# A change to a kernel

A Trainium2 kernel in Tile. Each change is traced through the code before it is run; then its result is given, and at the end why.

## The inputs

From the reference program:

~~~python
D_MODEL = 1024
BATCH = 1
SEQ = 1024
DEPTH = 1
POOL_GROUPS = 4
POOL_WINDOWS = (2, 4, 8, 16)
POOL_GROUP_W = 128
POOL_W = POOL_GROUPS * POOL_GROUP_W
POOL_OUT_GROUP_W = D_MODEL // POOL_GROUPS
ATTN_HEADS = 16
HEAD_DIM = 64
ATTN_W = ATTN_HEADS * HEAD_DIM
Q_BLOCK = 128
N_BRANCH = 2
IN_W = POOL_W + 3 * ATTN_W + ATTN_HEADS + N_BRANCH * D_MODEL
PEER_HEADS = 8
N_KEYS = 128
N_EXPERTS = N_KEYS * N_KEYS
PEER_HALF = 128
PEER_KEY_DIM = 2 * PEER_HALF
PEER_TOPK = 16
TOK_CHUNK = 128
N_MOD = 6
EPS = 1e-6
NEG_INF = -1e30
kernel_name = "hybrid_pool_fox_peer_adaln_block"
_drawn_inputs = setup_inputs
def setup_inputs(seed: int = 0) -> dict:
    key = jax.random.key(seed)
    ks = jax.random.split(key, 20)
    nrm = jax.random.normal
    d = D_MODEL
    x = nrm(ks[0], (BATCH, SEQ, d), jnp.float32)
    c = nrm(ks[1], (BATCH, d), jnp.float32)
    w_mod = nrm(ks[2], (DEPTH, d, N_MOD * d), jnp.float32) * (0.5 * d ** -0.5)
    b_mod = nrm(ks[3], (DEPTH, N_MOD * d), jnp.float32) * 0.02
    norm1_g = 1.0 + 0.02 * nrm(ks[4], (DEPTH, d), jnp.float32)
    w_in = nrm(ks[5], (DEPTH, d, IN_W), jnp.float32) * d ** -0.5
    b_f = jax.random.uniform(ks[6], (DEPTH, ATTN_HEADS), jnp.float32, 1.0, 4.0)
    w_pool = nrm(ks[7], (DEPTH, POOL_GROUPS, POOL_GROUP_W, POOL_OUT_GROUP_W), jnp.float32) * POOL_GROUP_W ** -0.5
    pool_scale = 1.0 + 0.02 * nrm(ks[8], (DEPTH, d), jnp.float32)
    w_out = nrm(ks[9], (DEPTH, d, d), jnp.float32) * d ** -0.5
    norm2_g = 1.0 + 0.02 * nrm(ks[10], (DEPTH, d), jnp.float32)
    peer_w_query = nrm(ks[11], (DEPTH, d, PEER_HEADS * PEER_KEY_DIM), jnp.float32) * d ** -0.5
    peer_sub_keys = nrm(ks[12], (DEPTH, PEER_HEADS, 2, N_KEYS, PEER_HALF), jnp.float32) * PEER_HALF ** -0.5
    peer_u = nrm(ks[13], (DEPTH, N_EXPERTS, d), jnp.float32) * d ** -0.5
    peer_v = nrm(ks[14], (DEPTH, N_EXPERTS, d), jnp.float32) * PEER_HEADS ** -0.5
    final_g = 1.0 + 0.02 * nrm(ks[15], (d,), jnp.float32)
    return {"x": x, "c": c, "w_mod": w_mod, "b_mod": b_mod, "norm1_g": norm1_g,
            "w_in": w_in, "b_f": b_f, "w_pool": w_pool, "pool_scale": pool_scale,
            "w_out": w_out, "norm2_g": norm2_g, "peer_w_query": peer_w_query,
            "peer_sub_keys": peer_sub_keys, "peer_u": peer_u, "peer_v": peer_v,
            "final_g": final_g}
def setup_inputs(seed=0):
    import zlib
    import numpy as np
    out = dict(_drawn_inputs(seed))
    spreads = {}
    factors = {'norm1_g': 5.014, 'pool_scale': 19.243, 'norm2_g': 31.448, 'final_g': 7.76}
    for name, (base, spread) in spreads.items():
        noise = np.random.default_rng([zlib.crc32(name.encode()), seed]).standard_normal(out[name].shape)
        drawn = base * np.exp(spread * noise) if base else spread * noise
        out[name] = __import__('jax').numpy.asarray(drawn.astype(out[name].dtype))
    for name, factor in factors.items():
        out[name] = (out[name] * factor).astype(out[name].dtype)
    return out
~~~

## The kernel

This version passes the check below. Parts that the changes do not touch are left out, as marked.

~~~python
from contextlib import ExitStack
import concourse.bass as bass
import concourse.tile as tile
from concourse import mybir
from concourse._compat import with_exitstack
F = mybir.dt.float32
R = mybir.dt.float32r
BF = mybir.dt.bfloat16
I32 = mybir.dt.int32
U32 = mybir.dt.uint32
AF = mybir.ActivationFunctionType
OP = mybir.AluOpType
AX = mybir.AxisListType
S = 1024
D = 1024
NCH = 8
HEADS = 16
PH = 8
TOPK = 16
WINDOWS = (2, 4, 8, 16)
EPS = 1e-6
NEG = -1e30
PHASES = ((0, 256), (256, 512), (768, 256))
DT0, DT1 = 1, 6
ND = (DT1 - DT0) * 128
NH = ND // 2
NC16 = ND // 16
GBUFS = 5
GSTEP = 1.46
CHW = 3.0
GC = 1.0
WX = (0, 0, 0)
RATES = (0.4, 1.2, 0.6)
WL = ((1, 4), (0, 1), (0, 1))
C_U, C_Q, C_K, C_V, C_F, C_GA, C_GB = 0, 4, 12, 20, 28, 29, 37
@with_exitstack
def block_kernel(ctx: ExitStack, tc: tile.TileContext, I, out, dbg=None):
    nc = tc.nc
    PS = bass.MemoryType.PSUM
    cst = ctx.enter_context(tc.tile_pool(name="cst", bufs=1))
    dram = ctx.enter_context(tc.tile_pool(name="dram", bufs=1, space=bass.MemoryType.DRAM))
    psum = ctx.enter_context(tc.tile_pool(name="psum", bufs=1, space=PS))
    sel = ctx.enter_context(tc.tile_pool(name="sel", bufs=1))
    gp = ctx.enter_context(tc.tile_pool(name="gp", bufs=1))
    W = {"i": 0, "m": 0}
    bg = {"todo": [], "credit": 0.0, "rate": 1.0}
    def tick(us):
        bg["credit"] += us * bg["rate"]
        while bg["todo"] and bg["credit"] > 0:
            cost = next(bg["todo"][0], None)
            if cost is None:
                bg["todo"].pop(0)
            else:
                bg["credit"] -= cost
        bg["credit"] = min(bg["credit"], 0.0)
    def drain(n=0):
        while len(bg["todo"]) > n:
            for _ in bg["todo"][0]:
                pass
            bg["todo"].pop(0)
    def z_tile(name="z"):
        return psum.tile([128, 512], F, name=name, tag="z", bufs=2)
    bank = {"n": 0, "free": True}
    def g_tile(name="G"):
        return psum.tile([128, 512], F, name=name, tag="G", bufs=1)
    def s_tile(name="s"):
        bank["n"] += 1
        if bank["free"] and bank["n"] % 3 == 0:
            return g_tile(name)
        return psum.tile([128, 512], F, name=name, tag="s", bufs=2)
    def pt_tile(name="pt"):
        return psum.tile([128, 512], F, name=name, tag="pt", bufs=2)
    def o_tile(name="o"):
        return psum.tile([128, 512], F, name=name, tag="o", bufs=1)
    ones = cst.tile([128, 128], F, name="ones")
    nc.vector.memset(ones, 1.0)
    ident = cst.tile([128, 128], F, name="ident")
    nc.gpsimd.affine_select(ident, ones, pattern=[[-1, 128]], compare_op=OP.is_equal, fill=0.0,
                            base=0, channel_multiplier=1)
    identb = cst.tile([128, 128], BF, name="identb")
# ... lines 81 to 84 left out
    maskb = cst.tile([128, 128], BF, name="maskb")
    nc.vector.tensor_copy(maskb, ones)
    iota = cst.tile([128, 128], F, name="iota")
    nc.gpsimd.iota(iota, pattern=[[1, 128]], base=0, channel_multiplier=0,
                   allow_small_or_imprecise_dtypes=True)
    epsc = cst.tile([128, 1], F, name="epsc")
    nc.vector.memset(epsc, EPS)
    corr = cst.tile([128, 4, 16], F, name="corr")
# ... lines 93 to 96 left out
    g1c = cst.tile([128, 8], F, name="g1c")
    g2c = cst.tile([128, 8], F, name="g2c")
    psc = cst.tile([128, 8], F, name="psc")
    bfc = cst.tile([16, 1], F, name="bfc")
    bm = cst.tile([128, 48], F, name="bm")
    modc = cst.tile([128, 48], F, name="modc")
    mts = cst.tile([48, 128], F, name="mts")
    uhist = cst.tile([128, 4, 16], F, name="uhist")
    nc.vector.memset(uhist, 0.0)
    flast = cst.tile([16, 1], F, name="flast")
# ... lines 107 to 109 left out
    modr = dram.tile([48, 128], F, name="modr")
    Fd = dram.tile([16, 2, S], F, name="Fd")
    kdh, kdl, vdh, vdl = {}, {}, {}, {}
    x1d = [dram.tile([128, D], F, name=f"x1d{t}") for t in range(8)]
    h2d = [dram.tile([128, D], F, name=f"h2d{t}") for t in range(8)]
    h2dT = [dram.tile([128, 8, ND], F, name=f"h2dT{x}") for x in range(2)]
    Gd = dram.tile([16, 128, NC16, 128], F, name="Gd")
    idx = {}
    gate = {}
    pairT = {}
    sh1, sc1, gt1, sh2, sc2, gt2 = (modc[:, 8 * i:8 * i + 8] for i in range(6))
    rs8 = cst.tile([128, 8], F, name="rs8")
    def mod_cols(mp, cb, lo, hi, bias=True):
        for i in range(lo, hi):
            wm = mp.tile([128, D], F, name="wm", tag="wm", bufs=4)
            d = nc.sync.dma_start(wm, I["w_mod"][i * 128:(i + 1) * 128, :])
            if lo >= 16:
                tc.keep_in_program_order(d)
            nc.vector.scalar_tensor_tensor(wm, wm, 1.0, cb, op0=OP.mult, op1=OP.mult,
                                           accum_out=modc[:, i:i + 1])
        if bias:
            nc.vector.tensor_add(modc[:, lo:hi], modc[:, lo:hi], bm[:, lo:hi])
    def mod_first(mp, cb):
        m2 = modc[:, 0:16].rearrange("p (a k) -> p k a", a=2)
        b2 = bm[:, 0:16].rearrange("p (a k) -> p k a", a=2)
        for k in range(8):
            mod_cols(mp, cb, k, k + 1, False)
            mod_cols(mp, cb, 8 + k, 9 + k, False)
            nc.vector.tensor_add(m2[:, k], m2[:, k], b2[:, k])
            nc.vector.scalar_tensor_tensor(sc1[:, k:k + 1], sc1[:, k:k + 1], 1.0, g1c[:, k:k + 1],
                                           op0=OP.add, op1=OP.mult)
    def rstd_rest(mp):
        ss = cst.tile([128, 6], F, name="ssr")
        for i in range(6):
            xt = mp.tile([128, D], F, name="wm", tag="wm", bufs=4)
            nc.sync.dma_start(xt, I["x"][(i + 2) * 128:(i + 3) * 128, :])
            nc.scalar.activation(xt, xt, AF.Square, accum_out=ss[:, i:i + 1])
            yield 1.0
        nc.scalar.activation(ss, ss, AF.Sqrt, scale=1.0 / D, bias=epsc)
        nc.vector.reciprocal(rs8[:, 2:8], ss)
    def mod_rest(mp, cb):
        nc.sync.dma_start(g2c, I["norm2_g"])
        for i in range(16, 48):
            yield 2.0
            mod_cols(mp, cb, i, i + 1)
        nc.vector.scalar_tensor_tensor(sc2, sc2, 1.0, g2c, op0=OP.add, op1=OP.mult)
    def mod_rows():
        mt = pt_tile("mt")
        nc.tensor.transpose(mt[:48, :128], modc, ident)
        nc.scalar.activation(mts, mt[:48, :128], AF.Copy)
        nc.sync.dma_start(modr, mts)
    def mod_row(i):
        return modr[8 * i:8 * i + 8, :].rearrange("a b -> (a b)").partition_broadcast(128)
    def rms(src, kind):
        ss = cst.tile([128, 4], F, name="ss", tag="ss" + kind, bufs=2)
        for h in range(2):
            junk = s_tile("junk")
            nc.scalar.activation(junk, src[:, h * 512:h * 512 + 512], AF.Square, accum_out=ss[:, h:h + 1])
        nc.vector.tensor_add(ss[:, 2:3], ss[:, 0:1], ss[:, 1:2])
        nc.scalar.activation(ss[:, 3:4], ss[:, 2:3], AF.Sqrt, scale=1.0 / D, bias=epsc)
        nc.vector.reciprocal(ss[:, 3:4], ss[:, 3:4])
        return ss[:, 3:4]
    def mv(dst, src):
        fix = lambda a: a.bitcast(F) if a.dtype == R else a
        nc.sync.dma_start(fix(dst), fix(src))
    def split(hi, lo, src, eng_lo):
        nc.scalar.activation(hi, src, AF.Copy)
        eng_lo.tensor_tensor(lo, src, hi.bitcast(F), op=OP.subtract)
    wcount = [0, (1, 1)]
    def wl_eng():
        wcount[0] += 1
        on_dve, per = wcount[1]
        return nc.vector if wcount[0] % per < on_dve else nc.gpsimd
    def load_w(src, eng=None):
        wr = W["p"].tile([128, 8, 128], F, name="wr", tag="wr", bufs=2)
        nc.sync.dma_start(wr, src)
        W["i"] = (W["i"] + 1) % (W["n"] + W["m"])
        wp, n = (W["p"], W["n"]) if W["i"] < W["n"] else (W["x"], W["m"])
        wh = wp.tile([128, 8, 128], R, name="wh", tag="wh", bufs=n)
        wl = wp.tile([128, 8, 128], R, name="wl", tag="wl", bufs=n)
        split(wh, wl, wr, eng or wl_eng())
        return wh, wl
    def w_row(name):
        return W["p"].tile([128, 8, 128], F, name=name, tag="wr", bufs=2).rearrange("p a b -> p (a b)")
    def mm3(ps, ah, al, bh, bl, start, stop):
        nc.tensor.matmul(ps, ah, bh, start=start, stop=False)
        nc.tensor.matmul(ps, ah, bl, start=False, stop=False)
        nc.tensor.matmul(ps, al, bh, start=False, stop=stop)
    class Ph:
        pass
    def tpool(name, side):
        return tc.alloc_tile_pool(name=name, bufs=1, side=side, reuse_waits="tile")
    def head(p):
        c = Ph()
        c.p = p
        c.t0, c.n = PHASES[p]
        c.NQ, c.qb0 = c.n // 128, c.t0 // 128
        c.KL = c.t0 + c.n
        c.near = "right" if p % 2 == 0 else "left"
        c.far = "left" if p % 2 == 0 else "right"
        c.big = tpool(f"big{p}", c.near)
        c.pooled, c.res = {}, {}
        n = c.n
        def tile_(tag, bufs=1, dt=F, w=None):
            if tag == "full" and w is None:
                return tile_(tag, bufs, dt, n + 16)[:, :n]
            return c.big.tile([128, w or n], dt, name=tag, tag=tag, bufs=bufs)
        def p_tile(name):
            return c.big.tile([128, D], F, name=name, tag="P", bufs=4)
        c.tile, c.p_tile = tile_, p_tile
        c.xs = []
        for i in range(c.NQ):
            xt = p_tile("xt")
            nc.sync.dma_start(xt, I["x"][c.t0 + i * 128:c.t0 + (i + 1) * 128, :])
            rs = rs8[:, c.qb0 + i:c.qb0 + i + 1] if p else rms(xt, "a")
            nc.vector.tensor_scalar(xt, xt, rs, None, op0=OP.mult)
            c.xs.append(xt)
        return c
    def to_T(c, tiles, sc, sh, th, tl, src):
        wh, wl = load_w(src)
        z = z_tile()[:, :c.n]
        def mm(k):
            mm3(z, wh[:, k], wl[:, k], th[:, k], tl[:, k], k == 0, k == 7)
        for k in range(8):
# ... lines 234 to 236 left out
            full = c.tile("full", 3)
# ... lines 238 to 244 left out
    def head2(c):
        n, t0 = c.n, c.t0
        c.hTh = c.big.tile([128, 8, n], R, name="hTh", tag="A")
        c.hTl = c.big.tile([128, 8, n], R, name="hTl", tag="B")
        z = to_T(c, c.xs, sc1, sh1, c.hTh, c.hTl, I["w_in"][C_F])
        zf, e1 = (c.tile("full", 3)[:16] for _ in range(2))
        nc.scalar.activation(zf, z[:16], AF.Identity, bias=bfc)
        nc.scalar.activation(e1, zf, AF.Abs)
        nc.scalar.activation(e1, e1, AF.Exp, scale=-1.0)
        nc.scalar.activation(e1, e1, AF.Ln, bias=1.0)
        nc.vector.scalar_tensor_tensor(e1, zf, 0.0, e1, op0=OP.min, op1=OP.subtract)
        nc.vector.tensor_tensor_scan(zf, e1, e1, flast, op0=OP.add, op1=OP.bypass)
        nc.vector.tensor_copy(flast, zf[:, n - 1:n])
        nc.vector.tensor_scalar(e1, zf, -1.0, None, op0=OP.mult)
        fhl = c.big.tile([48, n], R, name="fhl", tag="fhl", bufs=1)
        fh, fl = fhl[0:16], fhl[32:48]
        split(fh, fl, e1, nc.vector)
        mv(Fd[:, 0, t0:t0 + n], fh)
        mv(Fd[:, 1, t0:t0 + n], fl)
        if dbg and "F" in dbg:
            nc.sync.dma_start(dbg["F"][:, t0:t0 + n], zf)
    def proj(c, src, xh, xl):
        wh, wl = load_w(src)
        z = z_tile()[:, :c.n]
        for k in range(8):
            mm3(z, wh[:, k], wl[:, k], xh[:, k], xl[:, k], k == 0, k == 7)
        tick(24 * c.n * 0.00043)
        return z
    def u_unit(c, j):
        g, n = j // 2, c.n
        if j % 2:
            return
        w = WINDOWS[g]
        z = proj(c, I["w_in"][C_U + g], c.hTh, c.hTl)
        u = c.p_tile("u")[:, :n + 16]
        nc.vector.tensor_copy(u[:, :16], uhist[:, g, :])
        nc.scalar.activation(u[:, 16:], z, AF.Copy)
        nc.vector.tensor_copy(uhist[:, g, :], u[:, n:n + 16])
        cur, step = u, 1
        while step < w:
            nx = c.tile("full", 3, w=n + 16)
            b0 = 2 * step - 1
            nc.vector.tensor_add(nx[:, b0:], cur[:, b0:], cur[:, b0 - step:n + 16 - step])
            cur, step = nx, step * 2
        if c.p == 0:
            nc.vector.tensor_mul(cur[:, 16:32], cur[:, 16:32], corr[:, g, :])
        pl = c.tile("full", 3)
        nc.vector.scalar_tensor_tensor(pl, cur[:, 16:], 1.0 / w, u[:, 16:], op0=OP.mult, op1=OP.subtract)
        ph = c.tile("plh", 1, R)
        plo = c.tile("pll", 1, R)
        split(ph, plo, pl, nc.vector)
        wr = w_row("wpr")[:, :256]
        nc.sync.dma_start(wr, I["w_pool"][g])
        wh = c.big.tile([128, 256], R, name="wph", tag="wph", bufs=1)
        wl = c.big.tile([128, 256], R, name="wpl", tag="wpl", bufs=1)
        split(wh, wl, wr, nc.gpsimd)
        c.pooled[g] = (ph, plo, wh, wl)
    def g_unit(c, j):
        n = c.n
        z = proj(c, I["w_in"][C_GA + j], c.hTh, c.hTl)
        sA = c.tile("sA", 1)
        nc.scalar.activation(sA, z, AF.Sigmoid)
        z2 = proj(c, I["w_in"][C_GB + j], c.hTh, c.hTl)
        sB = c.tile("sB", 1)
        nc.scalar.activation(sB, z2, AF.Sigmoid)
        ph, plo, wh, wl = c.pooled[j // 2]
        E = slice((j % 2) * 128, (j % 2) * 128 + 128)
        z3 = z_tile()[:, :n]
        mm3(z3, wh[:, E], wl[:, E], ph, plo, True, True)
        nc.vector.scalar_tensor_tensor(sA, z3, psc[:, j:j + 1], sA, op0=OP.mult, op1=OP.mult)
        c.res[j] = (sA, sB)
    def phase(c, nxt):
        p, t0, n, NQ, qb0, KL, big = c.p, c.t0, c.n, c.NQ, c.qb0, c.KL, c.big
        wcount[1] = WL[p]
        hTh, hTl = c.hTh, c.hTl
# ... lines 320 to 323 left out
        def m_tile(tag, bufs=1, dt=F):
            return kq.tile([128, n], dt, name=tag, tag=tag, bufs=bufs)
        KS1, KS2, QS1, QS2 = {}, {}, {}, {}
        for a in range(2):
            lo = slice(64, 128) if a == 0 else slice(0, 64)
            KS1[a] = kq.tile([128, KL], R, name=f"ks1_{a}")
            KS2[a] = kq.tile([128, KL], R, name=f"ks2_{a}")
            nc.gpsimd.memset(KS2[a][lo].bitcast(F), 0.0)
            for s in range(2):
                QS1[s, a] = kq.tile([128, n], R, name=f"qs1_{s}{a}")
                QS2[s, a] = kq.tile([128, n], R, name=f"qs2_{s}{a}")
                nc.gpsimd.memset(QS2[s, a][lo].bitcast(F), 1.0)
        VH = kq.tile([128, KL // 128, 128], R, name="vh")
        VL = kq.tile([128, KL // 128, 128], R, name="vl")
        yd = [[dram.tile([128, n], F, name=f"yd{p}_{j}_{x}") for x in range(2)] for j in range(8)]
        def q_unit(j):
            s = j % 2
            z = proj(c, I["w_in"][C_Q + j], hTh, hTl)
            for a in range(2):
                H = slice(a * 64, a * 64 + 64)
                L = slice(64 - a * 64, 128 - a * 64)
                nc.scalar.activation(QS1[s, a][H], z[H], AF.Copy, scale=0.125)
                nc.scalar.activation(QS2[s, a][H], z[H], AF.Copy, scale=0.125)
                nc.vector.scalar_tensor_tensor(QS1[s, a][L], z[H], 0.125, QS1[s, a][H].bitcast(F),
                                               op0=OP.mult, op1=OP.subtract)
        def k_unit(j):
            z = proj(c, I["w_in"][C_K + j], hTh, hTl)
            T = slice(t0, t0 + n)
            for a in range(2):
                H = slice(a * 64, a * 64 + 64)
                L = slice(64 - a * 64, 128 - a * 64)
# ... lines 355 to 359 left out
                if not last:
                    kh = dram.tile([64, n], F, name=f"kdh{p}_{j}{a}")
                    kl = dram.tile([64, n], F, name=f"kdl{p}_{j}{a}")
# ... lines 363 to 365 left out
                for pp, (pt0, pn) in enumerate(PHASES[:p]):
                    TT = slice(pt0, pt0 + pn)
# ... lines 368 to 370 left out
        def v_unit(j):
            z = proj(c, I["w_in"][C_V + j], hTh, hTl)
            vt = c.tile("full", 3)
            nc.scalar.activation(vt, z, AF.Copy)
            pv = pt_tile()[:, :n]
            for i in range(NQ):
                nc.tensor.transpose(pv[:, i * 128:(i + 1) * 128], vt[:, i * 128:(i + 1) * 128], ident)
            B = slice(qb0, qb0 + NQ)
            pv3 = pv.rearrange("p (k e) -> p k e", k=NQ)
            split(VH[:, B], VL[:, B], pv3, nc.vector)
            if not last:
                vh = dram.tile([128, NQ, 128], F, name=f"vdh{p}_{j}")
                vl = dram.tile([128, NQ, 128], F, name=f"vdl{p}_{j}")
                vdh[p, j], vdl[p, j] = vh, vl
                mv(vh, VH[:, B])
                mv(vl, VL[:, B])
            for pp, (pt0, pn) in enumerate(PHASES[:p]):
                BB = slice(pt0 // 128, (pt0 + pn) // 128)
                mv(VH[:, BB], vdh[pp, j])
                mv(VL[:, BB], vdl[pp, j])
        def att_units(j):
            s = j % 2
            num = m_tile("num", 1)
            rb = m_tile("den", 1)
            dn = mi.tile([128, NQ, 2, 2], F, name="dn", tag="dn", bufs=2)
            units = []
            def s_part(a, q, Pt):
                i = qb0 + q
                Lk = (i + 1) * 128
                Q = slice(q * 128, q * 128 + 128)
                parts = [(c, min(c + 512, Lk)) for c in range(0, Lk, 512)]
                mx = mi.tile([128, 2], F, name="mx", tag="mx", bufs=4)
                tiles = []
                for x, (c0, c1) in enumerate(parts):
                    sp = s_tile()
                    w = c1 - c0
                    dg = c1 == Lk
                    nc.tensor.matmul(sp[:, :w], QS1[s, a][:, Q], KS1[a][:, c0:c1], start=True, stop=False)
                    nc.tensor.matmul(sp[:, :w], QS2[s, a][:, Q], KS2[a][:, c0:c1], start=False, stop=not dg)
                    if dg:
                        nc.tensor.matmul(sp[:, w - 128:w], identb, maskb, start=False, stop=True)
                    nc.vector.tensor_reduce(mx[:, x:x + 1], sp[:, :w], axis=AX.X, op=OP.max, negate=True)
                    tiles.append(sp)
                if len(parts) == 2:
                    nc.vector.tensor_tensor(mx[:, 0:1], mx[:, 0:1], mx[:, 1:2], op=OP.min)
                for x, ((c0, c1), sp) in enumerate(zip(parts, tiles)):
                    nc.scalar.activation(Pt[:, c0:c1], sp[:, :c1 - c0], AF.Exp, bias=mx[:, 0:1],
                                         accum_out=dn[:, q, a, x:x + 1])
                if len(parts) == 2:
                    nc.vector.tensor_add(dn[:, q, a, 0:1], dn[:, q, a, 0:1], dn[:, q, a, 1:2])
            def r_unit(pi):
                Qs = slice(2 * pi, 2 * pi + 2)
                rr = dn[:, Qs, :, 1]
                nc.vector.reciprocal(rr, dn[:, Qs, :, 0])
                re = mi.tile([128, 2, 2, 64], F, name="re", tag="re", bufs=1)
                nc.scalar.activation(re, rr[:, :, :, None].to_broadcast([128, 2, 2, 64]), AF.Copy)
                pr = pt_tile()
                for b in range(2):
                    nc.tensor.matmul(pr[:, b * 128:b * 128 + 128], re[:, b].rearrange("p a e -> p (a e)"), ident,
                                     start=True, stop=True)
                nc.scalar.activation(rb[:, pi * 256:pi * 256 + 256], pr[:, :256], AF.Copy)
            def s_unit(a, pi, Ps):
                for b in range(2):
                    Pt = p_tile("P")
                    s_part(a, 2 * pi + b, Pt)
                    Ps.append(Pt)
                    tick(0.11 * (qb0 + 2 * pi + b + 1))
            def o_unit(a, pi, Ps):
                i1 = qb0 + 2 * pi + 1
                H = slice(a * 64, a * 64 + 64)
                o = o_tile()
                for kg in range(0, i1 + 1, 2):
                    pt = pt_tile()
                    lastg = kg + 1 == i1
                    for c in range(2):
                        kb = kg + c
                        K = slice(kb * 128, kb * 128 + 128)
# ... lines 448 to 453 left out
                    th = mi.tile([128, 512], R, name="th", tag="th", bufs=2)
                    tl = mi.tile([128, 512], R, name="tl", tag="tl", bufs=2)
                    split(th[:, :w], tl[:, :w], pt[:, :w], nc.vector)
                    for c in range(2):
                        kb = kg + c
                        w0 = 128 if kb == i1 else 256
                        T = slice(c * 256, c * 256 + w0)
                        mm3(o[:, 256 - w0:256], VH[:, kb], VL[:, kb], th[:, T], tl[:, T], kb == 0, kb == i1)
                tick(0.55 * (i1 + 1))
                C = slice(pi * 256, pi * 256 + 256)
# ... lines 464 to 478 left out
            PS_ = {}
            def su(a, pi):
                PS_[a, pi] = []
                units.append(lambda: s_unit(a, pi, PS_[a, pi]))
            def ou(a, pi):
                units.append(lambda: o_unit(a, pi, PS_[a, pi]))
# ... lines 485 to 498 left out
        for j in range(8):
# ... lines 500 to 508 left out
            if j == 7:
                c.yh = big.tile([128, 8, n], R, name="yTh", tag="A")
                c.yl = big.tile([128, 8, n], R, name="yTl", tag="B")
                for jj in range(7):
                    mv(c.yh[:, jj], yd[jj][0])
                    mv(c.yl[:, jj], yd[jj][1])
            fin()
            if j < 7:
                k_unit(j + 1)
                v_unit(j + 1)
        W["m"] = 0
        kq.release()
        nc_ = nxt()
        if nc_:
            head2(nc_)
        x1 = []
        for i in range(NQ):
            xt = p_tile("x1")
            nc.sync.dma_start(xt, I["x"][t0 + i * 128:t0 + (i + 1) * 128, :])
            x1.append(xt)
        for e in range(8):
            z = proj(c, I["w_out"][e], c.yh, c.yl)
            ev = c.tile("full", 3)
            nc.scalar.activation(ev, z, AF.Copy, scale=gt1[:, e:e + 1])
            pt = pt_tile()
            for i in range(NQ):
                nc.tensor.transpose(pt[:, i * 128:(i + 1) * 128], ev[:, i * 128:(i + 1) * 128], ident)
            for i in range(NQ):
                E = slice(e * 128, e * 128 + 128)
                nc.vector.tensor_tensor(x1[i][:, E], x1[i][:, E], pt[:, i * 128:(i + 1) * 128], op=OP.add)
        if nc_:
            u_unit(nc_, 0)
            g_unit(nc_, 0)
        for i in range(NQ):
            tt = qb0 + i
            nc.sync.dma_start(x1d[tt], x1[i])
# ... lines 545 to 548 left out
        h2h = big.tile([128, 8, n], R, name="h2h", tag="A")
        h2l = big.tile([128, 8, n], R, name="h2l", tag="B")
# ... lines 551 to 553 left out
        if dl:
            T = slice(dl[0] * 128, dl[-1] * 128 + 128)
            o = (qb0 + dl[0] - DT0) * 128
            mv(h2dT[0][:, :, o:o + len(dl) * 128], h2h[:, :, T])
            mv(h2dT[1][:, :, o:o + len(dl) * 128], h2l[:, :, T])
        if gl:
            s2r, sh2r = w_row("s2r"), w_row("sh2r")
# ... lines 561 to 566 left out
        sp_ = sel if p == 2 else sel1
        tv = [sp_.tile([128, PH, 2, 16], F, name="mv", tag="mv", bufs=2 if p == 2 else 4) for _ in range(NQ)]
        tx = [sp_.tile([128, PH, 2, 16], U32, name="mxi", tag="mxi", bufs=2 if p == 2 else 4) for _ in range(NQ)]
        for ch in range(16):
            h, half = ch // 2, ch % 2
            z = proj(c, I["w_query"][ch], h2h, h2l) if ch else z0
            q2 = c.tile("full", 3)
            nc.scalar.activation(q2, z, AF.Copy)
            ky = big.tile([128, 128], F, name="ky", tag="ky", bufs=2)
            nc.sync.dma_start(ky, I["keys"][ch])
            ps = pt_tile()[:, :n]
            for i in range(NQ):
                nc.tensor.matmul(ps[:, i * 128:(i + 1) * 128], q2[:, i * 128:(i + 1) * 128], ky,
                                 start=True, stop=True)
            sc = big.tile([128, n], F, name="sc", tag="sc", bufs=1)
            nc.scalar.activation(sc, ps, AF.Copy)
            for i in range(NQ):
                s_ = sc[:, i * 128:(i + 1) * 128]
                m_, x_ = tv[i][:, h, half], tx[i][:, h, half]
                tmp = sel.tile([128, 128], F, name="tmp", tag="tmp", bufs=2)
# ... lines 587 to 593 left out
    def choose(tt, mv_, mx_):
        yield 0.0
        dense = DT0 <= tt < DT1
        buf = sel.tile([128, 1024], F, name="cand", tag="cand", bufs=1)
        cand = buf[:, :PH * 96].rearrange("p (h x) -> p h x", h=PH)
        oh = buf.rearrange("p (h k x) -> p h k x", h=PH, k=16)
        pk = sel.tile([128, 896], F, name="pk", tag="pk", bufs=1)
        a1, b1 = mv_[:, :, 0, :], mv_[:, :, 1, :]
        for o, r0, r1, w in ((0, 0, 2, 16), (32, 2, 4, 8), (48, 4, 16, 4)):
# ... lines 603 to 607 left out
        ts = sel.tile([128, PH, 16], F, name="ts", tag="ts", bufs=1)
        ti = sel.tile([128, PH, 16], U32, name="ti", tag="ti", bufs=1)
        for h in range(PH):
            tmp = sel.tile([128, 128], F, name="tmp", tag="tmp", bufs=2)[:, :96]
# ... lines 612 to 619 left out
        ra, rb, w0, w1, pf = (pk[:, i * 128:i * 128 + 128] for i in range(5))
        u0 = sel.tile([128, 128], U32, name="u0", tag="u0", bufs=1)
# ... lines 622 to 649 left out
        gt = sel.tile([128, PH, 16], F, name="gate", tag="gated" if dense else f"gate{tt}", bufs=1)
        nc.vector.tensor_tensor(gt, ts, ts[:, :, 0:1].to_broadcast([128, PH, 16]), op=OP.subtract)
        nc.scalar.activation(gt, gt, AF.Exp)
        dn = sel.tile([128, PH], F, name="dn", tag="dn", bufs=1)
        nc.vector.tensor_reduce(dn, gt, axis=AX.X, op=OP.add)
        nc.vector.reciprocal(dn, dn)
        nc.vector.tensor_tensor(gt, gt, dn[:, :, None].to_broadcast([128, PH, 16]), op=OP.mult)
        gf = gt.rearrange("p h k -> p (h k)")
        if not dense or (dbg and "idx" in dbg):
            ix = sel.tile([128, 128], I32, name=f"idx{tt}")
            nc.vector.scalar_tensor_tensor(ix, w0, 128.0, w1, op0=OP.mult, op1=OP.add)
            idx[tt] = ix
            gate[tt] = gf
        yield CHW
        if dense:
            tr = sel1.tile([128, 3, 128], F, name="pairT", tag="pairT", bufs=DT1 - DT0)
            pt = pt_tile()
            for x, src in enumerate((w0, w1, gf)):
                nc.tensor.transpose(pt[:, x * 128:(x + 1) * 128], src, ident)
            nc.scalar.activation(tr, pt[:, :384].rearrange("p (a b) -> p a b", a=3), AF.Copy)
            pairT[tt] = tr
        if dbg and "idx" in dbg:
            nc.sync.dma_start(dbg["idx"][tt * 128:(tt + 1) * 128], ix)
            nc.sync.dma_start(dbg["gate"][tt * 128:(tt + 1) * 128], gate[tt])
    def gather(table, col):
        g = gp.tile([128, D], F, name="g", tag="g", bufs=GBUFS)
        d = nc.gpsimd.indirect_dma_start(out=g, out_offset=None, in_=table,
                                         in_offset=bass.IndirectOffsetOnAxis(ap=col, axis=0))
        tc.keep_in_program_order(d)
        return g
    def experts(tt):
        h2 = gp.tile([128, D], F, name="h2", tag="ha", bufs=1)
        nc.sync.dma_start(h2, h2d[tt])
        dots = gp.tile([128, 128], F, name="dots", tag="dots", bufs=1)
        for k in range(128):
            yield GSTEP
            g = gather(I["peer_u"], idx[tt][:, k:k + 1])
            nc.vector.scalar_tensor_tensor(g, g, 1.0, h2, op0=OP.mult, op1=OP.mult, accum_out=dots[:, k:k + 1])
        nc.scalar.activation(dots, dots, AF.Gelu)
        nc.vector.tensor_mul(dots, dots, gate[tt])
        acc = gp.tile([128, D], F, name="acc", tag="ha", bufs=1)
        for k in range(128):
            yield GSTEP
            g = gather(I["peer_v"], idx[tt][:, k:k + 1])
            if k == 0:
                nc.vector.tensor_scalar(acc, g, dots[:, 0:1], None, op0=OP.mult)
            else:
                nc.vector.scalar_tensor_tensor(acc, g, dots[:, k:k + 1], acc, op0=OP.mult, op1=OP.add)
        yield GSTEP
        r0 = gp.tile([128, D], F, name="r0", tag="g", bufs=GBUFS)
        nc.sync.dma_start(r0, mod_row(5))
        nc.vector.tensor_tensor(acc, acc, r0, op=OP.mult)
        finish(tt, acc, lambda nm: gp.tile([128, D], F, name=nm, tag="g", bufs=GBUFS), "g")
    def finish(tt, acc, row, kind):
        r1, r2 = row("r1"), row("r2")
        nc.sync.dma_start(r1, x1d[tt])
        nc.sync.dma_start(r2, I["final_g"].partition_broadcast(128))
        nc.vector.tensor_tensor(acc, acc, r1, op=OP.add)
        rs = rms(acc, kind)
        nc.vector.scalar_tensor_tensor(acc, acc, rs, r2, op0=OP.mult, op1=OP.mult)
        nc.sync.dma_start(out[tt * 128:(tt + 1) * 128, :], acc)
    def gates(gb, tt):
        Gb = {}
        tr = pairT[tt]
        dg = gb.tile([128, 2, 128], F, name="dg", tag="dg", bufs=1)
        du = gb.tile([128, 128], I32, name="du", tag="du", bufs=1)
        nc.vector.tensor_copy(du, tr[:, 1])
        nc.vector.tensor_scalar(du, du, 4, None, op0=OP.logical_shift_right)
        nc.vector.tensor_copy(dg[:, 0], du)
        nc.vector.scalar_tensor_tensor(dg[:, 1], dg[:, 0], -16.0, tr[:, 1], op0=OP.mult, op1=OP.add)
        def digits(c):
            T = slice(c * 16, c * 16 + 16)
            hi = gb.tile([128, 16, 8], F, name="hi", tag="hi", bufs=2)
            lo = gb.tile([128, 16, 16], F, name="lo", tag="lo", bufs=2)
            for o, d, n in ((hi, 0, 8), (lo, 1, 16)):
                nc.vector.tensor_tensor(o, iota[:, None, :n].to_broadcast([128, 16, n]),
                                        dg[:, d, T][:, :, None].to_broadcast([128, 16, n]), op=OP.is_equal)
            nc.gpsimd.tensor_tensor(hi, hi, tr[:, 2, T][:, :, None].to_broadcast([128, 16, 8]), op=OP.mult)
            return hi, lo
        def prep(q):
            if q % 4 == 0:
                Gb["d"] = digits(q // 4)
            hi, lo = Gb["d"]
            T = slice(q * 4, q * 4 + 4)
            X = slice(q % 4 * 4, q % 4 * 4 + 4)
            o1 = gb.tile([128, 4, 128], F, name="o1", tag="o1", bufs=3)
            o2 = gb.tile([128, 4, 8, 16], F, name="o2", tag="o2", bufs=3)
            nc.gpsimd.tensor_tensor(o2, hi[:, X, :, None].to_broadcast([128, 4, 8, 16]),
                                    lo[:, X, None, :].to_broadcast([128, 4, 8, 16]), op=OP.mult)
            nc.vector.tensor_tensor(o1, iota[:, None, :].to_broadcast([128, 4, 128]),
                                    tr[:, 0, T][:, :, None].to_broadcast([128, 4, 128]), op=OP.is_equal)
            return o1, o2.rearrange("p t a b -> p t (a b)")
        def use(q, o1, o2):
            c, r = divmod(q, 4)
            if r == 0:
                Gb[0] = gb.tile([128, 16, 8, 16], F, name="Gb", tag="Gb", bufs=2)
            ps = g_tile()
            for b in range(4):
                nc.tensor.matmul(ps[:, b * 128:(b + 1) * 128], o1[:, b], o2[:, b], start=True, stop=True)
            nc.scalar.activation(Gb[0][:, :, :, 4 * r:4 * r + 4].rearrange("p g i t -> p t (g i)"),
                                 ps.rearrange("p (t i) -> p t i", t=4), AF.Copy)
            if r == 3:
                nc.sync.dma_start(Gd[:, :, (tt - DT0) * 8 + c, :].rearrange("g p x -> p g x"),
                                  Gb[0].rearrange("p g i t -> p g (i t)"))
        last = None
        for q in range(32):
            yield GC
            cur = prep(q)
            if last:
                yield 0.1
                use(q - 1, *last)
            last = cur
        use(31, *last)
    def dense_experts():
        wcount[1] = (0, 1)
        dd = tpool("dd", "left")
        h2h = dd.tile([128, 8, ND], R, name="h2h")
        h2l = dd.tile([128, 8, ND], R, name="h2l")
        for k in range(8):
            mv(h2h[:, k], h2dT[0][:, k])
            mv(h2l[:, k], h2dT[1][:, k])
        acc = dd.tile([128, 8, ND], F, name="accT")
        A = {}
        def up(e):
            if e % 8 == 0:
                Gg = dd.tile([128, NC16, 8, 16], F, name="Gg", tag="Gg", bufs=1)
                nc.sync.dma_start(Gg, Gd[e // 8].rearrange("p c (i t) -> p c i t", i=8))
                A["G"] = Gg
            wh, wl = load_w(I["ut"][e])
            G = A["G"][:, :, e % 8, :]
            A[e] = []
            for h in range(2):
                z = (z_tile() if h == 0 else pt_tile())[:, :NH]
                T = slice(h * NH, h * NH + NH)
                for k in range(8):
                    mm3(z, wh[:, k], wl[:, k], h2h[:, k, T], h2l[:, k, T], k == 0, k == 7)
                ge = dd.tile([128, NH], F, name="ge", tag="ge", bufs=3)
                ah = dd.tile([128, NH], R, name="ah", tag="ah", bufs=16)
                al = dd.tile([128, NH], R, name="al", tag="al", bufs=16)
                nc.scalar.activation(ge, z, AF.Gelu)
                ge3 = ge.rearrange("p (c t) -> p c t", t=16)
                nc.vector.tensor_tensor(ge3, ge3, G[:, h * NC16 // 2:(h + 1) * NC16 // 2], op=OP.mult)
                split(ah, al, ge, nc.vector)
                A[e].append((ah, al))
                tick(12 * ND * 0.00043)
        def down(gr, c):
            wh, wl = load_w(I["vt"][gr * 8 + c], nc.vector if c % 4 else nc.gpsimd)
            for h in range(2):
                o = s_tile("oT")[:, :NH]
                T = slice(h * NH, h * NH + NH)
# ... lines 800 to 812 left out
        for c in range(8):
            nc.scalar.activation(acc[:, c], acc[:, c], AF.Copy, scale=gt2[:, c:c + 1])
        for i in range(DT1 - DT0):
            yt = A["G"].rearrange("p a b c -> p (a b c)")[:, (i % 4) * D:(i % 4) * D + D]
            for hf in range(2):
                pt = pt_tile()
                for c in range(4):
                    nc.tensor.transpose(pt[:, c * 128:(c + 1) * 128],
                                        acc[:, hf * 4 + c, i * 128:(i + 1) * 128], ident)
                nc.scalar.activation(yt[:, hf * 512:hf * 512 + 512], pt, AF.Copy)
            finish(DT0 + i, yt, w_row, "d")
        dd.release()
    W["p"], W["n"] = tpool("wp", "right"), 2
    sel1 = tpool("sel1", "left")
    mp = tpool("mod", "left")
    cb = mp.tile([128, D], F, name="cb")
    nc.sync.dma_start(cb, I["c"].partition_broadcast(128))
    c = head(0)
    mod_first(mp, cb)
    nc.sync.dma_start(bfc, I["b_f"])
    nc.sync.dma_start(psc, I["pool_scale"])
    head2(c)
    u_unit(c, 0)
    g_unit(c, 0)
    bg["todo"] += [rstd_rest(mp), mod_rest(mp, cb)]
    def next_head(p):
        def f():
            if p == 1:
                drain()
                mod_rows()
                mp.release()
            return head(p)
        return f
    c, ch = phase(c, next_head(1))
    bg["todo"] += ch + [experts(tt) for tt in range(DT0)]
    bg["rate"] = RATES[0]
    c, ch = phase(c, next_head(2))
    gb = tpool("gb", "left")
    bank["free"] = False
    rest_ = bg["todo"]
    bg["todo"] = [gates(gb, t) for t in range(DT0, 2)]
    for i, g in enumerate(ch):
        bg["todo"] += [g] + ([gates(gb, 2 + i)] if 2 + i < DT1 else [])
    bg["rate"] = RATES[1]
    c, ch = phase(c, lambda: None)
    drain()
    gb.release()
    bank["free"] = True
    sel1.release()
    W["p"].release()
    W["p"], W["n"] = tpool("wd", "right"), 3
    bg["todo"] = ch + rest_ + [experts(tt) for tt in range(DT1, 8)]
    bg["rate"] = RATES[2]
    dense_experts()
    drain()
    W["p"].release()
_OUT = (1, 1024, 1024)
def _layout(inputs):
    import numpy as np
    g = {k: np.asarray(v) for k, v in inputs.items()}
    def col(a):
        return np.ascontiguousarray(a.reshape(-1, 128).T)
    def chunks(w):
        return np.ascontiguousarray(w.reshape(8, 128, -1, 128).transpose(2, 1, 0, 3))
    w = g["w_in"][0]
    o_f = 512 + 3 * 1024
    w_in = np.concatenate([chunks(w[:, :o_f]), chunks(w[:, o_f:o_f + 128]), chunks(w[:, o_f + 16:])])
    return {
        "x": np.ascontiguousarray(g["x"][0]),
        "c": np.ascontiguousarray(g["c"][0]),
        "w_mod": np.ascontiguousarray(g["w_mod"][0].T),
        "b_mod": col(g["b_mod"][0]),
        "norm1_g": col(g["norm1_g"][0]),
        "norm2_g": col(g["norm2_g"][0]),
        "pool_scale": col(g["pool_scale"][0]),
        "b_f": np.ascontiguousarray(g["b_f"][0].reshape(16, 1)),
        "w_in": w_in,
        "w_pool": np.ascontiguousarray(g["w_pool"][0]),
        "w_out": chunks(g["w_out"][0]),
        "w_query": chunks(g["peer_w_query"][0]),
        "keys": np.ascontiguousarray(g["peer_sub_keys"][0].transpose(0, 1, 3, 2).reshape(16, 128, 128)),
        "peer_u": np.ascontiguousarray(g["peer_u"][0]),
        "ut": np.ascontiguousarray(g["peer_u"][0].reshape(128, 128, 8, 128).transpose(1, 3, 2, 0)),
        "vt": np.ascontiguousarray(g["peer_v"][0].reshape(128, 16, 8, 8, 128).transpose(1, 3, 0, 2, 4)).reshape(128, 128, 8, 128),
        "peer_v": np.ascontiguousarray(g["peer_v"][0]),
        "final_g": np.ascontiguousarray(g["final_g"]),
    }
def kernel(**inputs):
    import concourse.bacc as _bacc
    import concourse.tile as _tile
    from concourse.bass_utils import run_bass_kernel_spmd as _run
    nc = _bacc.Bacc("TRN2", target_bir_lowering=False, num_devices=1)
    lay = _layout(inputs)
    I = {n: nc.dram_tensor(n, a.shape, mybir.dt.from_np(a.dtype), kind="ExternalInput").ap() for n, a in lay.items()}
    out = nc.dram_tensor("out_0", [S, D], F, kind="ExternalOutput").ap()
    with _tile.TileContext(nc, schedule_with_timeline_sim=True) as tc:
        block_kernel(tc, I, out)
    r = _run(nc, [lay], core_ids=[0])
    return r.results[0]["out_0"].reshape(_OUT)
~~~

## The check

Each version is built for the chip and then run in the instruction-level simulator with its race detector on. The run must end, and the outputs must be finite and agree with the reference within bounds. A version can fail by a data race, a semaphore race, a deadlock, NaN or inf, wrong values, a read of memory that it has not written, or a refusal by the build. The simulator fills memory that was never written with NaN and refuses most reads of bytes that still belong to an earlier tile. Tile gives a tile its slot at its first write; tiles of one tag take their slots in the order in which the code first writes them, while other ready work may be reordered; a deadlock over slots is found when the kernel is built.

## Change 1, to the kernel above

~~~diff
--- before.py
+++ after.py
@@ -20,17 +20,20 @@
 WINDOWS = (2, 4, 8, 16)
 EPS = 1e-6
 NEG = -1e30
-PHASES = ((0, 256), (256, 512), (768, 256))
+PHASES = ((0, 512), (512, 256), (768, 256))
 DT0, DT1 = 1, 6
 ND = (DT1 - DT0) * 128
 NH = ND // 2
 NC16 = ND // 16
-GBUFS = 5
+GBUFS = 3
+GMORE = 2
 GSTEP = 1.46
 CHW = 3.0
 GC = 1.0
+WO = 0
+HP = 500
 WX = (0, 0, 0)
-RATES = (0.4, 1.2, 0.6)
+RATES = (0.7, 0.8, 0.65)
 WL = ((1, 4), (0, 1), (0, 1))
 C_U, C_Q, C_K, C_V, C_F, C_GA, C_GB = 0, 4, 12, 20, 28, 29, 37
 @with_exitstack
@@ -119,9 +122,9 @@
     pairT = {}
     sh1, sc1, gt1, sh2, sc2, gt2 = (modc[:, 8 * i:8 * i + 8] for i in range(6))
     rs8 = cst.tile([128, 8], F, name="rs8")
-    def mod_cols(mp, cb, lo, hi, bias=True):
+    def mod_cols(cb, lo, hi, bias=True):
         for i in range(lo, hi):
-            wm = mp.tile([128, D], F, name="wm", tag="wm", bufs=4)
+            wm = gp.tile([128, D], F, name="wm", tag="g", bufs=GBUFS)
             d = nc.sync.dma_start(wm, I["w_mod"][i * 128:(i + 1) * 128, :])
             if lo >= 16:
                 tc.keep_in_program_order(d)
@@ -129,29 +132,30 @@
                                            accum_out=modc[:, i:i + 1])
         if bias:
             nc.vector.tensor_add(modc[:, lo:hi], modc[:, lo:hi], bm[:, lo:hi])
-    def mod_first(mp, cb):
+    def mod_first(cb):
         m2 = modc[:, 0:16].rearrange("p (a k) -> p k a", a=2)
         b2 = bm[:, 0:16].rearrange("p (a k) -> p k a", a=2)
         for k in range(8):
-            mod_cols(mp, cb, k, k + 1, False)
-            mod_cols(mp, cb, 8 + k, 9 + k, False)
+            mod_cols(cb, k, k + 1, False)
+            mod_cols(cb, 8 + k, 9 + k, False)
             nc.vector.tensor_add(m2[:, k], m2[:, k], b2[:, k])
             nc.vector.scalar_tensor_tensor(sc1[:, k:k + 1], sc1[:, k:k + 1], 1.0, g1c[:, k:k + 1],
                                            op0=OP.add, op1=OP.mult)
-    def rstd_rest(mp):
-        ss = cst.tile([128, 6], F, name="ssr")
-        for i in range(6):
-            xt = mp.tile([128, D], F, name="wm", tag="wm", bufs=4)
-            nc.sync.dma_start(xt, I["x"][(i + 2) * 128:(i + 3) * 128, :])
-            nc.scalar.activation(xt, xt, AF.Square, accum_out=ss[:, i:i + 1])
+    def rstd_rest():
+        t1 = PHASES[1][0] // 128
+        ss = cst.tile([128, 8 - t1], F, name="ssr")
+        for i in range(t1, 8):
+            xt = gp.tile([128, D], F, name="wm", tag="g", bufs=GBUFS)
+            nc.sync.dma_start(xt, I["x"][i * 128:(i + 1) * 128, :])
+            nc.scalar.activation(xt, xt, AF.Square, accum_out=ss[:, i - t1:i - t1 + 1])
             yield 1.0
         nc.scalar.activation(ss, ss, AF.Sqrt, scale=1.0 / D, bias=epsc)
-        nc.vector.reciprocal(rs8[:, 2:8], ss)
-    def mod_rest(mp, cb):
+        nc.vector.reciprocal(rs8[:, t1:8], ss)
+    def mod_rest(cb):
         nc.sync.dma_start(g2c, I["norm2_g"])
         for i in range(16, 48):
             yield 2.0
-            mod_cols(mp, cb, i, i + 1)
+            mod_cols(cb, i, i + 1)
         nc.vector.scalar_tensor_tensor(sc2, sc2, 1.0, g2c, op0=OP.add, op1=OP.mult)
     def mod_rows():
         mt = pt_tile("mt")
@@ -302,10 +306,10 @@
     def g_unit(c, j):
         n = c.n
         z = proj(c, I["w_in"][C_GA + j], c.hTh, c.hTl)
-        sA = c.tile("sA", 1)
+        sA = c.tile("sA", 2)
         nc.scalar.activation(sA, z, AF.Sigmoid)
         z2 = proj(c, I["w_in"][C_GB + j], c.hTh, c.hTl)
-        sB = c.tile("sB", 1)
+        sB = c.tile("sB", 2)
         nc.scalar.activation(sB, z2, AF.Sigmoid)
         ph, plo, wh, wl = c.pooled[j // 2]
         E = slice((j % 2) * 128, (j % 2) * 128 + 128)
@@ -390,8 +394,8 @@
                 mv(VL[:, BB], vdl[pp, j])
         def att_units(j):
             s = j % 2
-            num = m_tile("num", 1)
-            rb = m_tile("den", 1)
+            num = m_tile("num", 2)
+            rb = m_tile("den", 2)
             dn = mi.tile([128, NQ, 2, 2], F, name="dn", tag="dn", bufs=2)
             units = []
             def s_part(a, q, Pt):
@@ -518,15 +522,21 @@
                 v_unit(j + 1)
         W["m"] = 0
         kq.release()
+        if p == 2:
+            hx = W["hx"] = tpool("hx", "left")
+            W["h2"] = [hx.tile([128, 8, ND], R, name=f"h2x{x}") for x in range(2)]
+            for k in range(8):
+                for x in range(2):
+                    mv(W["h2"][x][:, k], h2dT[x][:, k])
         nc_ = nxt()
-        if nc_:
-            head2(nc_)
         x1 = []
         for i in range(NQ):
             xt = p_tile("x1")
             nc.sync.dma_start(xt, I["x"][t0 + i * 128:t0 + (i + 1) * 128, :])
             x1.append(xt)
         for e in range(8):
+            if nc_ and e == WO:
+                head2(nc_)
             z = proj(c, I["w_out"][e], c.yh, c.yl)
             ev = c.tile("full", 3)
             nc.scalar.activation(ev, z, AF.Copy, scale=gt1[:, e:e + 1])
@@ -564,9 +574,8 @@
                 nc.gpsimd.tensor_tensor(x1[i], x1[i], s2r, op=OP.mult)
                 nc.gpsimd.tensor_tensor(x1[i], x1[i], sh2r, op=OP.add)
                 nc.sync.dma_start(h2d[qb0 + i], x1[i])
-        sp_ = sel if p == 2 else sel1
-        tv = [sp_.tile([128, PH, 2, 16], F, name="mv", tag="mv", bufs=2 if p == 2 else 4) for _ in range(NQ)]
-        tx = [sp_.tile([128, PH, 2, 16], U32, name="mxi", tag="mxi", bufs=2 if p == 2 else 4) for _ in range(NQ)]
+        tv = [sel.tile([128, PH, 2, 16], F, name="mv", tag="mv", bufs=4) for _ in range(NQ)]
+        tx = [sel.tile([128, PH, 2, 16], U32, name="mxi", tag="mxi", bufs=4) for _ in range(NQ)]
         for ch in range(16):
             h, half = ch // 2, ch % 2
             z = proj(c, I["w_query"][ch], h2h, h2l) if ch else z0
@@ -662,7 +671,7 @@
             gate[tt] = gf
         yield CHW
         if dense:
-            tr = sel1.tile([128, 3, 128], F, name="pairT", tag="pairT", bufs=DT1 - DT0)
+            tr = W["gb"].tile([128, 3, 128], F, name="pairT", tag="pairT", bufs=DT1 - DT0)
             pt = pt_tile()
             for x, src in enumerate((w0, w1, gf)):
                 nc.tensor.transpose(pt[:, x * 128:(x + 1) * 128], src, ident)
@@ -671,8 +680,14 @@
         if dbg and "idx" in dbg:
             nc.sync.dma_start(dbg["idx"][tt * 128:(tt + 1) * 128], ix)
             nc.sync.dma_start(dbg["gate"][tt * 128:(tt + 1) * 128], gate[tt])
+    X = {"i": 0, "p": None}
+    def g_row(name):
+        X["i"] = (X["i"] + 1) % (GBUFS + (GMORE if X["p"] else 0))
+        if X["i"] < GBUFS:
+            return gp.tile([128, D], F, name=name, tag="g", bufs=GBUFS)
+        return X["p"].tile([128, D], F, name=name, tag="g", bufs=GMORE)
     def gather(table, col):
-        g = gp.tile([128, D], F, name="g", tag="g", bufs=GBUFS)
+        g = g_row("g")
         d = nc.gpsimd.indirect_dma_start(out=g, out_offset=None, in_=table,
                                          in_offset=bass.IndirectOffsetOnAxis(ap=col, axis=0))
         tc.keep_in_program_order(d)
@@ -696,10 +711,10 @@
             else:
                 nc.vector.scalar_tensor_tensor(acc, g, dots[:, k:k + 1], acc, op0=OP.mult, op1=OP.add)
         yield GSTEP
-        r0 = gp.tile([128, D], F, name="r0", tag="g", bufs=GBUFS)
+        r0 = g_row("r0")
         nc.sync.dma_start(r0, mod_row(5))
         nc.vector.tensor_tensor(acc, acc, r0, op=OP.mult)
-        finish(tt, acc, lambda nm: gp.tile([128, D], F, name=nm, tag="g", bufs=GBUFS), "g")
+        finish(tt, acc, g_row, "g")
     def finish(tt, acc, row, kind):
         r1, r2 = row("r1"), row("r2")
         nc.sync.dma_start(r1, x1d[tt])
@@ -761,20 +776,17 @@
             last = cur
         use(31, *last)
     def dense_experts():
+        h2h, h2l = W["h2"]
         wcount[1] = (0, 1)
-        dd = tpool("dd", "left")
-        h2h = dd.tile([128, 8, ND], R, name="h2h")
-        h2l = dd.tile([128, 8, ND], R, name="h2l")
-        for k in range(8):
-            mv(h2h[:, k], h2dT[0][:, k])
-            mv(h2l[:, k], h2dT[1][:, k])
+        dd = tpool("dd", "right")
+        W["x"], W["m"] = dd, 1
+        X["p"] = dd
         acc = dd.tile([128, 8, ND], F, name="accT")
         A = {}
         def up(e):
             if e % 8 == 0:
-                Gg = dd.tile([128, NC16, 8, 16], F, name="Gg", tag="Gg", bufs=1)
-                nc.sync.dma_start(Gg, Gd[e // 8].rearrange("p c (i t) -> p c i t", i=8))
-                A["G"] = Gg
+                A["G"] = dd.tile([128, NC16, 8, 16], F, name="Gg", tag="Gg", bufs=1)
+                nc.sync.dma_start(A["G"], Gd[e // 8].rearrange("p c (i t) -> p c i t", i=8))
             wh, wl = load_w(I["ut"][e])
             G = A["G"][:, :, e % 8, :]
             A[e] = []
@@ -821,50 +833,46 @@
                                         acc[:, hf * 4 + c, i * 128:(i + 1) * 128], ident)
                 nc.scalar.activation(yt[:, hf * 512:hf * 512 + 512], pt, AF.Copy)
             finish(DT0 + i, yt, w_row, "d")
+        W["m"], X["p"] = 0, None
+        drain()
         dd.release()
     W["p"], W["n"] = tpool("wp", "right"), 2
-    sel1 = tpool("sel1", "left")
-    mp = tpool("mod", "left")
-    cb = mp.tile([128, D], F, name="cb")
+    cb = gp.tile([128, D], F, name="cb", tag="ha", bufs=1)
     nc.sync.dma_start(cb, I["c"].partition_broadcast(128))
     c = head(0)
-    mod_first(mp, cb)
+    mod_first(cb)
     nc.sync.dma_start(bfc, I["b_f"])
     nc.sync.dma_start(psc, I["pool_scale"])
     head2(c)
     u_unit(c, 0)
     g_unit(c, 0)
-    bg["todo"] += [rstd_rest(mp), mod_rest(mp, cb)]
+    bg["todo"] += [rstd_rest(), mod_rest(cb)]
     def next_head(p):
         def f():
             if p == 1:
                 drain()
                 mod_rows()
-                mp.release()
             return head(p)
         return f
     c, ch = phase(c, next_head(1))
-    bg["todo"] += ch + [experts(tt) for tt in range(DT0)]
+    gb = W["gb"] = tpool("gb", "right")
+    bank["free"] = False
+    late = [experts(tt) for tt in range(DT0)]
+    bg["todo"] = ch[:DT0] + [f for i in range(DT0, 4) for f in (ch[i], gates(gb, i))]
     bg["rate"] = RATES[0]
     c, ch = phase(c, next_head(2))
-    gb = tpool("gb", "left")
-    bank["free"] = False
-    rest_ = bg["todo"]
-    bg["todo"] = [gates(gb, t) for t in range(DT0, 2)]
-    for i, g in enumerate(ch):
-        bg["todo"] += [g] + ([gates(gb, 2 + i)] if 2 + i < DT1 else [])
+    bg["todo"] += [f for i in range(4, DT1) for f in (ch[i - 4], gates(gb, i))] + late
     bg["rate"] = RATES[1]
     c, ch = phase(c, lambda: None)
+    rest_ = late if late[0] in bg["todo"] else []
+    bg["todo"] = [f for f in bg["todo"] if f not in late]
     drain()
     gb.release()
     bank["free"] = True
-    sel1.release()
-    W["p"].release()
-    W["p"], W["n"] = tpool("wd", "right"), 3
     bg["todo"] = ch + rest_ + [experts(tt) for tt in range(DT1, 8)]
     bg["rate"] = RATES[2]
     dense_experts()
-    drain()
+    W["hx"].release()
     W["p"].release()
 _OUT = (1, 1024, 1024)
 def _layout(inputs):
~~~

### Trace

1. The diff, hunk by hunk.
- Constants: `PHASES` becomes (0,512), (512,256), (768,256); `GBUFS` 5→3; new `GMORE`, `WO`, `HP`; `RATES` altered.
- `mod_cols`, `mod_first`, `rstd_rest`, `mod_rest`: `wm`/`xt` move from pool `mp` to `gp` tag "g"; `rs8[:, t1:8]`, `ssr` width `8 - t1`.
- `g_unit`: `sA`, `sB` bufs 2. `att_units`: `num`, `den` bufs 2.
- `phase`, after `kq.release()`: at `p == 2`, pool `hx` (left), two tiles `[128, 8, ND]` loaded from `h2dT`.
- `head2(nc_)` moves into the `w_out` loop at `e == WO`.
- `tv`, `tx` all in `sel`, bufs 4.
- `pairT` moves to `W["gb"]`.
- `g_row` rotates over `gp` "g" (3) and `X["p"]` "g" (2); used by `gather`, `r0`, `finish`.
- `dense_experts`: reads `W["h2"]`; `dd` on the right; `W["x"], W["m"] = dd, 1`; `drain()` before `dd.release()`.
- Main: `cb` in `gp` tag "ha"; `mp`, `sel1`, `wd` removed; `gb` opened after phase 0 on the right; background lists rebuilt; `hx` released.

2. Phase geometry. Phase 0: n=512, NQ=4, qb0=0, KL=512. Phase 1: n=256, NQ=2, qb0=4, KL=768. Phase 2: n=256, NQ=2, qb0=6, KL=1024. `z_tile()[:, :c.n]` at 512 is one bank. `o_unit` works on pairs, `i1 = qb0 + 2 * pi + 1`, which is odd for qb0 = 0, 4, 6, so `lastg = kg + 1 == i1` is reached.

3. `rstd_rest`: t1 = 512 // 128 = 4. `ss` is [128,4]; i = 4..7 write columns 0..3; `reciprocal(rs8[:, 4:8], ss)`. `head(1)` reads `rs8[:, 4:6]`, `head(2)` reads `rs8[:, 6:8]`; phase 0 uses `rms`. `next_head(1)` calls `drain()` before `head(1)`, so the write is traced before both reads.

4. Slots of "g" and "ha". Each `wm` is loaded, read once in place, and dead, so 3 slots rotate. `cb` holds the single "ha" slot until the last `mod_cols(cb, 47, 48)`, drained in phase 0. The next "ha" tile is `h2` in `experts(0)`, queued only in `late`, after phase 1. In `finish`, `r1` and `r2` are live together with `r0` already read: three at most in three slots. No cycle arises here.

5. Tag "P" (bufs 4) in phase 0: `head(0)` writes four `xt`, all read by `to_T` in `head2(c)` before `u_unit` takes `p_tile("u")`. Later four `x1` tiles fill the tag of `big0`. The moved `head2(nc_)` uses `nc_.big`, a different pool, and the "z" tag; its `z` is consumed by `activation(zf, z[:16], ...)` before the `w_out` `proj` needs a second slot. With WO = 0 it has only moved past the `x1` loads.

6. Who writes `h2dT` before the new load? The writers are under `if dl:`: `o = (qb0 + dl[0] - DT0) * 128`, `mv(h2dT[0][:, :, o:o + len(dl) * 128], ...)`. The line forming `dl` is left out. The dense tiles are `DT0 <= tt < DT1`, i.e. 1..5, ND = 640. By the printed offsets, tiles 1,2,3 of phase 0 give columns 0..384; tiles 4,5 of phase 1 give o = (4+0−1)·128 = 384, columns 384..640. Phase 2 holds tiles 6, 7, neither dense. So both writers are traced in phases 0 and 1, before the `p == 2` load, and `h2dT` is a pool tile whose read-after-write Tile tracks. `mv` bitcasts the R destination to F, so the sync DMA casts nothing; the Trainium skill, page "DMA: Bandwidth & Descriptors", allows a cast only on the GpSimd path. `dense_experts` reads `W["h2"]` before `W["hx"].release()`.

7. Background order and `mv`/`mxi` slots (4 each). Phase 0 takes all four. Queue in phase 1: ch0, ch1, gates1, ch2, gates2, ch3, gates3. Phase 1's two `tv` tiles are first written in its query loop and need tiles 0 and 1 freed, i.e. `choose(0)` and `choose(1)` traced earlier. If they were traced later, on the same VectorE queue, a slot cycle would be possible. Credit in phase 1 attention: per j, about six `proj` at 24·256·0.00043 = 2.64 gives 16; `o_unit` 0.55·6·2 = 6.6; `s_unit` 0.11·11·2 = 2.4; total 25 per j, 200 over 8, times 0.7 = 140. The printed costs are `CHW` 3 per `choose` and about 35 per `gates`. ch0 and ch1 head the queue and finish early; the left-out yields of `choose` cannot be counted.

8. Phase 2's `tv` need tiles 2 and 3 freed: ch2 (after one `gates`), ch3 (after two, about 80 of printed cost) likely fall within phase 1's credit. Tiles 4 and 5 stay live until ch4, ch5, making four live at most, equal to `bufs=4`.

9. `pairT`: `W["gb"]` is set after phase 0 returns; `choose` starts with `yield 0.0` and is a generator, run only in phase 1 or later. Five dense tiles use five slots. Each `gates(gb, i)` follows `ch[i]` in a queue consumed from `bg["todo"][0]`, so `pairT[tt]` exists. `drain()` precedes `gb.release()`. `Gd` columns (tt−1)·8+c cover 0..39 = NC16, all traced before the `Gg` loads.

10. Bank "G". `bank["free"] = False` now covers phases 1 and 2, the whole span of `gates`, so `s_tile` never takes G while `use` needs it. `s_part` holds at most two parts (Lk ≤ 1024) in the two "s" slots. If `experts(0)` reaches `rms` inside a tick, the tick falls after `s_part` has traced its `Exp` reads.

11. `late`. `experts(0)` needs `idx[0]` (ch0), `h2d[0]`, `x1d[0]`, `modr`, all from phase 0 or early phase 1. If unfinished it is pulled out before `drain()` and resumed after ch6, ch7; if finished, `rest_ = []`. ch6 and ch7 write `idx6`/`gate6` names of their own.

12. `g_row` with `dd`: X["i"] runs 0..4; values 3, 4 take `dd` "g". At the end `X["p"] = None` precedes `drain()`; modulo 3 maps 4→2, 3→1, valid. A generator yields before `gather`, so no `dd` tile is held unread across the release. `load_w` with n=2, m=1 sends every third `wh`/`wl` to `dd`, bufs 1, consumed by its own matmuls. `W["m"] = 0` resets it.

13. Space. Dense stage per partition: `hx` 40 KiB; `dd` acc 20, Gg 20, ge 3.75, ah+al 40, wh+wl 8, g 8 = 99.75; `wp` wr 8 + 16 = 24; `gp` 12 + 4 + 0.5; `sel` about 19; `cst` about 3. Total near 203 KiB against about 208 usable by the Trainium skill, page "SBUF — State Buffer". Against the passing version: "g" 20 KiB both ways, weights 32 KiB both ways, `mv`/`mxi` +4 KiB. At the end of phase 2, `hx` 40 replaces `kq` beside `big2` and `gb`. The 512-token phase now has KL 512, not 768, and lacks `sel1`. Release order per side: `dd` is opened after `gb.release()`; whether `big2` is gone depends on left-out lines 587–593.

14. Weighing. No certain fault follows from the printed lines. The riskiest new access is the early `hx` load of `h2dT`, closed by `PHASES[1] = (512, 256)`, which puts dense tile 5 in phase 1's `mv(h2dT...)`. The remaining risks are SBUF space in the dense stage (about 5 KiB of margin) and a slot cycle. The forecast is a pass.

Verdict before the run: it passes the check (chance of passing: 66 in 100).

### Result

The version passed the check.

## Why change 1 passed

A near version deadlocked:

~~~text
DeadlockException: Deadlock detected!
Tile h2x_16279 (needed by I-16281, InstDMACopy from kernel.py::178) is waiting for a slot of tag 'h2x' (without tag= or offset=, a tile's tag is its name) of pool 'hx' (bufs=1); all of that tag's slots are held by h2x_16278.
Tile Gg_19031 (needed by I-19032, InstDMACopy from kernel.py::789) is waiting for a slot of tag 'Gg' (without tag= or offset=, a tile's tag is its name) of pool 'dd' (bufs=1); all of that tag's slots are held by Gg_17699.
[cut]
~~~

From that version to this one:

~~~diff
--- before.py
+++ after.py
@@ -525,5 +525,5 @@
         if p == 2:
             hx = W["hx"] = tpool("hx", "left")
-            W["h2"] = [hx.tile([128, 8, ND], R, name="h2x") for _ in range(2)]
+            W["h2"] = [hx.tile([128, 8, ND], R, name=f"h2x{x}") for x in range(2)]
             for k in range(8):
                 for x in range(2):
~~~

The version holds because each new buffer has a slot of its own for as long as it is read. The most fragile place is the new pool `hx`. `tpool` opens it with `bufs=1`, and both halves `h2h, h2l = W["h2"]` stay live through `dense_experts`.

The message states the deciding rule: "without tag= or offset=, a tile's tag is its name". In the near version both tiles were named "h2x", so they shared one tag with one slot. h2x_16278, the `x = 0` half, which the code writes first, took that slot at its first write. The load of h2x_16279 (I-16281) waits for that slot.

The slot frees only after every reader of h2x_16278 has run. Those readers are the `mm3` calls in `up`, whose second matmul, `matmul(ps, ah, bl, start=False, stop=False)`, needs `h2l`. That closes the cycle. The wait on `Gg` is likely downstream: Gg_17699 is read by multiplies on `ge`, which need those matmuls.

The passing line `name=f"h2x{x}"` makes two tags, `h2x0` and `h2x1`, each with one slot of 8·640·4 = 20480 bytes per partition. In the original kernel the distinct names "h2h" and "h2l" gave the same protection. A deadlock found at build gives no program. The passing version on a chip: not run.

The trace in hindsight. Steps 6 to 12 carried the forecast. No step tested whether the two `hx` tiles get separate slots, the risk the near run shows; step 13 only assumed 40 KiB.

Step 13 has a false number, and it carries into the total. "ge 3.75" gives a `dd` total of 99.75, which is right, and `mv`/`mxi` +4 KiB is right as well (eight slots of 1 KiB in `sel` in place of four). But "`sel` about 19" is too low: the printed tiles alone give `mv`/`mxi` 8, `cand` 4, `pk` 3.5, `ts`, `ti` and `u0` 1.5, `tmp` 1, four gate tags 2 and three `idx` tiles 1.5, which is 21.5 KiB. The total is therefore near 205 KiB or more, not 203, and the margin that step 14 puts at about 5 KiB is about 3 at most. `kq` at KL=1024, n=256 takes 16 + 8 + 8 + 4 = 36 KiB, plus 8 for `th` and `tl`, 1 for `re` and 2 for `yh` and `yl`: near 47 KiB.

Steps 6, 7 and 13 rested on left-out lines. The result settles SBUF space, release order and the `mv`/`mxi` slot cycle.

To carry over. When a change allocates several tiles in a loop or comprehension from a `bufs=1` pool without `tag=`, `offset=` or a `bufs=` of their own, check that their names differ if they must be live together, since the name is then the tag and that tag has one slot.
